# A change to a kernel

A Trainium2 kernel in raw Bass. Each change is traced through the code before it is run; then its result is given, and at the end why.

## The inputs

From the reference program:

~~~python
D_MODEL = 1024
BATCH = 1
SEQ = 256
DEPTH = 2
GRID_W = 64
Q_BLOCK = 128
EPS = 1e-6
MIN_FORGET = 1e-20
A_HEADS = 6
A_KV_HEADS = 2
A_GROUP = A_HEADS // A_KV_HEADS
A_HEAD_DIM = 64
A_AXIS_DIM = A_HEAD_DIM // 2
ROPE_THETA = 10000.0
A_WIDTH = A_HEADS * A_HEAD_DIM
A_KV_WIDTH = A_KV_HEADS * A_HEAD_DIM
B_HEADS = 4
B_HEAD_DIM = 48
B_V_DIM = 2 * B_HEAD_DIM
B_QK_WIDTH = B_HEADS * 2 * B_HEAD_DIM
B_WIDTH = B_HEADS * B_V_DIM
C_HEADS = 4
C_KEY_DIM = 64
C_VAL_DIM = 64
C_KEY_WIDTH = C_HEADS * C_KEY_DIM
C_VAL_WIDTH = C_HEADS * C_VAL_DIM
C_CHUNK = 16
D_MIX = A_WIDTH + B_WIDTH + C_VAL_WIDTH
IN_SPLITS = (A_WIDTH, A_KV_WIDTH, A_KV_WIDTH,
             B_QK_WIDTH, B_QK_WIDTH, B_WIDTH,
             C_KEY_WIDTH, C_KEY_WIDTH, C_KEY_WIDTH, C_VAL_WIDTH, C_VAL_WIDTH)
IN_COLS = A_WIDTH + 2 * A_KV_WIDTH + 2 * B_QK_WIDTH + B_WIDTH + 3 * C_KEY_WIDTH + 2 * C_VAL_WIDTH
D_FF = 2816
CONV_W = 3
HEAD_DIM = 64
D_MIX_2 = D_MODEL
D_FF_2 = 2752
NEG_INF = -1e30
def setup_inputs(seed=0):
    out = dict(first_inputs(seed))
    for name, value in second_inputs(seed + 1).items():
        if name != "x":
            out[name + "_2"] = value
    return out
def setup_inputs(seed=0):
    import zlib
    import numpy as np
    out = dict(_drawn_inputs(seed))
    spreads = {}
    factors = {'a_q_norm': 8.0,
     'a_k_norm': 8.0,
     'b_q_norm': 4.32,
     'b_k_norm': 4.499,
     'b_sub_norm': 4.035,
     'c_lb_logits': 3.246,
     'c_out_norm': 6.294,
     'conv_b': 3.641,
     'ev_conv_b_2': 4.69,
     'ev_ln_g_2': 3.803,
     'ev_ln_b_2': 22.419,
     'ev_q_norm_g_2': 8.0,
     'ev_k_norm_g_2': 8.0,
     'ev_sinks_2': 200.0,
     'od_q_norm_g_2': 8.0,
     'od_k_norm_g_2': 8.0,
     'od_pool_scale_2': 9.214}
    for name, (base, spread) in spreads.items():
        noise = np.random.default_rng([zlib.crc32(name.encode()), seed]).standard_normal(out[name].shape)
        drawn = base * np.exp(spread * noise) if base else spread * noise
        out[name] = __import__('jax').numpy.asarray(drawn.astype(out[name].dtype))
    for name, factor in factors.items():
        out[name] = (out[name] * factor).astype(out[name].dtype)
    return out
~~~

## The kernel

This version passes the check below. Parts that the changes do not touch are left out, as marked.

~~~python
import math
import numpy as np
P = 128
D = 1024
SEQ = 256
DC = D // P
FC = 22
KD = FC // 2
RING = 4
EPS = 1e-6
LOWEST = -3.0e38
PHASES = [("mix1", 0), ("ffn1", 0), ("mix1", 1), ("ffn1", 1), ("ffn2", 0), ("even", 0),
          ("ffn2", 1), ("ffn2", 2), ("odd", 0), ("ffn2", 3)]
IN_UNITS = {"mix1": 26, "even": 14, "odd": 16}
UNITS = {"mix1": 26 + 8, "even": 14 + 8, "odd": 16 + 8, "ffn1": 2 * FC + 16, "ffn2": 2 * FC - 1 + 16}
# ... lines 16 to 29 left out
ROW_LAM, ROW_SUB, ROW_CON, ROW_SINK, NROW = 0, 384, 384 + 768, 384 + 768 + 512, 384 + 768 + 512 + 8
# ... lines 31 to 70 left out
def build_program(nc, xin, wa, wb, prm_d, row_d, const_d, bias_d, mask_d, pw_d, out):
# ... lines 72 to 77 left out
    NPH = len(PHASES)
    U0 = [sum(UNITS[k] for k, _ in PHASES[:n]) for n in range(NPH + 1)]
    NU = U0[-1]
    is_mix = [k in IN_UNITS for k, _ in PHASES]
# ... lines 82 to 89 left out
    with ctx:
        def sb(name, shape, dt=f32, c=ctx):
            return c.enter_context(nc.sbuf_tensor(name, shape, dt))
        def sem(name):
            return ctx.enter_context(nc.semaphore(name))
        raw = sb("raw", [P, RING, KD * P])
        wh = sb("wh", [P, RING, KD * P], r32)
        wl = sb("wl", [P, RING, KD * P], r32)
        x = sb("x", [P, DC * SEQ])
        hx = sb("hx", [P, 2, DC * SEQ], r32)
        hh, hl = hx[:, 0, :], hx[:, 1, :]
        mx = sb("mx", [P, 2, DC * SEQ], r32)
        mh, ml = mx[:, 0, :], mx[:, 1, :]
# ... lines 103 to 108 left out
        sq = sb("sq", [P, 2 * SEQ])
        acc = sb("acc", [P, SEQ])
# ... lines 111 to 132 left out
        gb = [ctx.enter_context(nc.psum_tensor(f"gb{n}", [P, 512], f32)) for n in range(4)]
        mb = [ctx.enter_context(nc.psum_tensor(f"mb{n}", [P, 512], f32)) for n in range(4)]
        atf = at[:, :, :, :].rearrange("p a b c -> p (a b c)")
# ... lines 136 to 149 left out
        def mc(buf, c, n=1):
            return buf[:, c * SEQ:(c + n) * SEQ]
# ... lines 152 to 166 left out
        s_sqx = sem("x_chunk_squared")
        s_hi, s_lo, s_pe = sem("w_hi_ready"), sem("w_lo_ready"), sem("unit_multiplied")
# ... lines 169 to 171 left out
        s_acc, s_ss, s_lg = sem("squares_summed"), sem("x_sum_ready"), sem("x_log_ready")
# ... lines 173 to 176 left out
        s_ko = sem("out_chunk_multiplied")
        s_eps, s_ini, s_inie = sem("eps_set"), sem("start_values"), sem("start_exps")
        NAMES = ("qk_squared qk_sums qk_log qk_rsd qk_normed v_transposed v_tokens scores maxima exps "
                 "probs probs_turned probsT attn_out mix_hi mix_lo").split()
        OWN = {"mix1": ("rotated roped attn_copied mix_psum mix_sbuf gate_sigs gates_ready k_packed level_scores diag_copied level_copied totals q_up k_up stats "
                        "stats_log stats_rsd c_copied").split(),
               "even": "sigmoids diagonals operands taps_multiplied convolved ln_operand ln_sum ln_log ln_rsd ln_out ln_sig".split(), "odd": ["mix_psum", "pooled"]}
        M = {n: {w: sem(f"{k}{l}_{w}") for w in NAMES + OWN[k]}
             for n, (k, l) in enumerate(PHASES) if k in IN_UNITS}
        def norm_gain(n):
            kind, l = PHASES[n]
            return {"mix1": ("n1", 8 * l), "ffn1": ("nf", 8 * l), "even": ("n2", 8), "odd": ("n2", 32),
                    "ffn2": ("n2", 8 * (0, 2, 3, 5)[l % 4])}[kind]
        def qk_groups(kind, l):
            if kind == "mix1":
# ... lines 192 to 196 left out
        V_GROUPS = {"mix1": [(M1_AV, 1, 0), (M1_CG, 2, 768), (M1_CV, 2, 512), (M1_BV, 2, 128), (M1_BV + 2, 1, 384)],
                    "even": [(8, 1, 0)], "odd": [(0, 2, 0), (2, 2, 256)]}
        def heads(kind):
            if kind == "mix1":
# ... lines 201 to 203 left out
                              -(2.0 ** (-2.0 * (h + 1))) * 48 ** 0.5, 128 + 96 * h, 96, None, 0, h=h) for h in range(4)])
            if kind == "even":
                return [Head([(10 + c, 9, 64 * g)], 64, 1.0, 64 * g, 64, 4 + c, 64 * g, sink=c + 4 * g)
                        for c in range(4) for g in range(2)]
            return [Head([(4 + 2 * (h // 2), 5 + 2 * (h // 2), 64 * (h % 2))], 64, 1.0, 64 * h, 64, h // 2, 64 * (h % 2), cnt=True)
# ... lines 209 to 214 stand in the diff
        W = {"mix1": [(1, "sqr", 0), (2, "sum", 0), (2, "norm", 0), (3, "sqr", 1), (4, "sum", 1), (4, "norm", 1),
                      (5, "rotate", 0), (5, "rope", 0), (6, "turn", 0), (7, "rotate", 1), (7, "rope", 1),
                      (9, "attn", 0), (10, "attn", 1), (11, "attn", 2), (12, "attn", 3), (13, "attn", 4), (13, "gates", 0),
                      (14, "attn", 5), (16, "level", 0), (17, "turn", 1), (17, "level", 1), (18, "turn", 2),
                      (18, "level", 2), (19, "level", 3), (19, "turn", 3), (20, "level", 4), (20, "turn", 4), (20, "sqr", 2),
# ... lines 220 to 228 stand in the diff
                      (7, "conv", 9), (8, "taps", 3), (8, "conv", 10), (8, "diag", 4), (9, "turn", 0), (9, "convolved", 0),
                      (9, "conv", 11), (9, "diag", 5), (10, "diag", 6), (11, "sqr", 0), (11, "diag", 7), (12, "sum", 0),
                      (12, "norm", 0), (12, "sqr", 1), (12, "taps", 4), (13, "attn", 0), (13, "sum", 1), (13, "norm", 1),
                      (13, "sqr", 2), (13, "taps", 5), (14, "attn", 1), (14, "sum", 2), (14, "norm", 2), (14, "attn", 2),
                      (14, "taps", 6), (14, "attn", 3), (14, "taps", 7), (14, "attn", 4), (14, "convolved", 1),
                      (14, "attn", 5), (14, "ln", 0), (14, "ln", 1), (14, "attn", 6), (14, "ln", 2), (14, "attn", 7),
                      (14, "attn", 8), (14, "kout", 0), (14, "ln", 3), (14, "attn", 9), (14, "ln", 4),
                      (14, "kout", 1), (14, "attn", 10), (14, "ln", 5), (14, "ksplit", 0), (14, "attn", 11), (14, "ksplit", 1)],
             "odd": [(2, "turn", 0), (4, "turn", 1), (5, "sqr", 0), (6, "sum", 0), (6, "norm", 0), (7, "sqr", 1), (8, "sum", 1),
                     (8, "norm", 1), (8, "attn", 0), (9, "sqr", 2), (9, "attn", 1), (10, "sum", 2), (10, "norm", 2),
                     (10, "attn", 2), (11, "sqr", 3), (11, "attn", 3), (12, "sum", 3), (12, "norm", 3), (12, "attn", 4),
                     (13, "attn", 5), (14, "attn", 6), (14, "pool", 0), (15, "attn", 7), (15, "pool", 1), (16, "attn", 8),
                     (16, "kout", 0), (16, "pool", 2), (16, "attn", 9), (16, "kout", 1), (16, "pool", 3), (16, "ksplit", 0),
                     (16, "attn", 10), (16, "kout", 2), (16, "ksplit", 1), (16, "attn", 11), (16, "ksplit", 2)]}
        def outputs(kind, what, t):
            if what == "attn":
# ... lines 245 to 248 left out
            return {"post": 3, "pool": 1}.get(what, 0)
# ... lines 250 to 257 left out
        def sums_of(o):
            return gb[o % 4][:, o // 4 * SEQ:(o // 4 + 1) * SEQ]
        INIT_STEP = 8
        def bank_of(kind, u):
            if kind == "even":
                return u % 3
            return u % 4 if kind != "mix1" or u < 13 else u % 2
        def taps_of(part):
            return range(8 * part, min(31, 8 * part + 8))
        def freed_by(kind, u):
            return max([v + 1 for v in range(u) if bank_of(kind, v) == bank_of(kind, u)] + [0])
# ... lines 269 to 274 left out
        def placed(kind, what):
            return sum(w == what for _, w, _ in W[kind])
        K0 = [(DC - 1) * sum(is_mix[:n]) for n in range(NPH)]
# ... lines 278 to 281 left out
        def _(sp):
# ... lines 283 to 294 left out
            def load(i, slot, src, width):
                if not isinstance(i, int) or i >= RING:
                    sp.wait_ge(s_lo, i - (RING - 1))
                sp.dma_start(raw[:, slot, 0:width], src).then_inc(s_raw[slot], 16)
            for n, (kind, l) in enumerate(PHASES):
                if is_mix[n]:
# ... lines 301 to 303 left out
                    for u in range(UNITS[kind]):
                        i = U0[n] + u
# ... lines 306 to 308 left out
                else:
                    with sp.Fori(0, UP[kind] // 4) as it:
                        for j in range(4):
                            i = U0[n] + j
                            load(it * 4 + i, i % RING, AP(wa.tensor, it * (4 * P * DC * P) + (na + j) * (P * DC * P),
                                                          [[DC * P, P], [1, DC * P]]), DC * P)
                    for u in range(UP[kind] // 4 * 4, UP[kind]):
                        load(U0[n] + u, (U0[n] + u) % RING, wa[na + u, :, :], DC * P)
                    na += UP[kind]
                    with sp.Fori(0, 4) as it:
                        for j in range(4):
                            i = U0[n] + UP[kind] + j
# ... lines 321 to 323 left out
            for c in range(DC):
                sp.wait_ge(s_xo, DC * (NPH - 1) + c + 1)
# ... lines 326 to 328 left out
        def _(pool):
            steps = [0]
            def link(ins):
                steps[0] += 1
                ins.then_inc(s_pch, 1)
                pool.wait_ge(s_pch, steps[0])
            nc.gpsimd.memset(gs[:, :, :], 0.0).then_inc(s_eps, 1)
            nc.gpsimd.memset(eps[:, :], EPS).then_inc(s_eps, 1)
            def norm(n):
                for c in range(DC):
                    pool.wait_ge(s_xo, DC * (n - 1) + c + 1)
                    xc = x[:, c * SEQ:(c + 1) * SEQ]
# ... lines 341 to 348 stand in the diff
                            ins.then_inc(s_acc, 1)
            def square(m, n, g, group):
                c, gains, _ = group
                w = len(gains) * SEQ
                pool.wait_ge(s_y, Y0[n] + c + len(gains))
                if g >= 1:
                    pool.wait_ge(m["qk_normed"], g)
                nc.gpsimd.tensor_tensor(sq[:, 0:w], yc(c, len(gains)), yc(c, len(gains)), ALU.mult).then_inc(m["qk_squared"], 1)
            def key_level(m, b):
# ... lines 358 to 366 left out
                for hp in range(2):
                    kv = view(kk[:, hp, 0, 0:1], [[2 * w, nblk // 2], [SEQ + w, 2], [1, w]])
                    tot = view(src[:, 3 * hp + 1, 1:2], [[2, nblk // 2], [step - 1, 2], [0, w]])
                    ins = nc.gpsimd.tensor_tensor(kv, kv, tot, ALU.mult)
                ins.then_inc(m["k_up"], 1)
# ... lines 372 to 379 left out
            def pool_chunk(m, c, n):
# ... lines 381 to 385 left out
                link(nc.gpsimd.tensor_copy(qqf[:, 8:8 + SEQ], yc(12 + c)))
                for k in range(c + 1):
                    a, b = bufs[k % 2], bufs[(k + 1) % 2]
                    link(nc.gpsimd.tensor_tensor(b[:, 8:8 + SEQ], a[:, 8:8 + SEQ], a[:, 8 - 2 ** k:8 - 2 ** k + SEQ], ALU.add))
                p, sums = atf[:, c * SEQ:(c + 1) * SEQ], bufs[(c + 1) % 2]
                nc.gpsimd.tensor_tensor(p[:, 0:16], sums[:, 8:24], con[:, C_INV + 16 * c:C_INV + 16 * (c + 1)], ALU.mult)
                inv = con[:, C_INV + 16 * c + 15:C_INV + 16 * c + 16]
                link(nc.gpsimd.tensor_tensor(p[:, 16:SEQ], sums[:, 24:8 + SEQ], view(inv, [[0, SEQ - 16]]), ALU.mult))
                nc.gpsimd.tensor_tensor(p, p, yc(12 + c), ALU.subtract).then_inc(m["pooled"], 1)
            for n, (kind, l) in enumerate(PHASES):
                if n:
                    norm(n)
                if is_mix[n]:
                    for _, what, g in W[kind]:
                        if what == "sqr":
                            square(M[n], n, g, qk_groups(kind, l)[g])
# ... lines 402 to 420 left out
        def _(act):
            def split(i, slot, nt, loaded):
                act.wait_ge(s_raw[slot], loaded)
                if not isinstance(i, int) or i >= RING:
                    act.wait_ge(s_pe, i - (RING - 1))
                nc.scalar.activation(wh[:, slot, 0:nt * P], raw[:, slot, 0:nt * P], ACT.Copy).then_inc(s_hi, 1)
            def split_next(i):
                if i < NU:
                    split(i, i % RING, k_tiles(i), 16 * (i // RING + 1))
            def gain_hi(n, c):
                if n < NPH:
                    if n:
                        act.wait_ge(s_xo, c + (DC * (n - 1) + 1))
                    gain, g0 = norm_gain(n)
                    g = PRM[gain] + g0
                    if isinstance(c, int):
                        part, at0 = slice(c * SEQ, (c + 1) * SEQ), slice(g + c, g + c + 1)
# ... lines 438 to 447 stand in the diff
                nc.scalar.activation(rstd[:, :], rstd[:, :], ACT.Exp, scale=-0.5).then_inc(s_rs, 1)
            def softmax_exp(m, hs, t):
                h = hs[t]
                for k in range(len(h.rows)):
                    r = row0(hs, t) + k
# ... lines 453 to 455 left out
                    for qt in range(2):
# ... lines 457 to 460 left out
                        ins = nc.scalar.activation(pr[:, r % 6, cs], src, ACT.Exp, bias=small[:, o:o + 1], scale=h.d ** -0.5,
                                                   accum_out=acc_out)
                    if h.sink is not None:
                        for qt in range(2):
                            o = 2 * (r % 4) + qt
                            ins = nc.scalar.activation(small[:, 24 + o:25 + o], row[:, ROW_SINK + h.sink:ROW_SINK + h.sink + 1],
                                                       ACT.Exp, bias=small[:, o:o + 1])
                    ins.then_inc(m["exps"], 1)
            def pack_keys(m, v):
# ... lines 470 to 476 left out
                for hp in range(2):
                    ins = nc.scalar.activation(kc[v % 2][:, hp, :].rearrange("p (a b c) -> p a b c", b=2, c=w),
                                               view(kk[:, hp, 0, 0:1], [[2 * w, SEQ // (2 * w)], [SEQ + w, 2], [1, w]]),
                                               ACT.Copy)
                ins.then_inc(m["k_packed"], 1)
# ... lines 482 to 502 left out
            def do(what, g, m, n, kind, l):
                if what == "sum":
# ... lines 505 to 507 left out
                    nc.scalar.activation(sq[:, 0:w], MISC[:, 0:w], ACT.Ln, bias=eps[:, 0:1], scale=1.0 / d).then_inc(m["qk_log"], 1)
                    act.wait_ge(m["qk_log"], g + 1)
                    nc.scalar.activation(sq[:, 0:w], sq[:, 0:w], ACT.Exp, scale=-0.5).then_inc(m["qk_rsd"], 1)
# ... lines 511 to 516 left out
                elif what == "gates":
                    act.wait_ge(s_y, Y0[n] + M1_CG + 2)
                    nc.scalar.activation(atf[:, 0:8 * SEQ], yc(M1_CQ, 8), ACT.Sigmoid).then_inc(m["gate_sigs"], 1)
                    roots()
                elif what == "level":
                    if g == 0:
                        pack_keys(m, 1)
                        act.wait_ge(m["level_scores"], 1)
                        for b in range(2):
                            nc.scalar.activation(square_blocks(b), level_bank(gb[2 + b]), ACT.Copy).then_inc(m["diag_copied"], 1)
                    elif g < NL:
                        pack_keys(m, g + 1)
                    elif g == NL + 1:
                        act.wait_ge(m["level_scores"], NL + 2)
                        for b in range(2):
                            nc.scalar.activation(cross_blocks(b), level_bank(gb[2 + b]), ACT.Copy).then_inc(m["diag_copied"], 1)
                elif what == "cout":
                    act.wait_ge(m["mix_psum"], 1)
                    nc.scalar.activation(tmo[:, :, 384:640], pair(gb[2][:, :]), ACT.Copy).then_inc(m["c_copied"], 1)
                elif what == "post":
# ... lines 537 to 540 left out
                    for k, (c, w) in enumerate([(3, 2), (5, 2), (7, 1)]):
                        act.wait_ge(m["mix_psum"], k + 2)
                        nc.scalar.activation(mc(mh, c, w), mb[(0, 1, 3)[k]][:, 0:w * SEQ], ACT.Copy).then_inc(m["mix_hi"], 1)
                elif what == "sig":
                    act.wait_ge(s_y, Y0[n] + 2 * g + 2)
                    nc.scalar.activation(yc(2 * g + 1), yc(2 * g + 1), ACT.Sigmoid).then_inc(m["sigmoids"], 1)
                    if g == 3:
                        roots()
# ... lines 549 to 554 left out
                elif what == "convolved":
                    c = 2 * g + 1
                    act.wait_ge(m["taps_multiplied"], 4 * g + 4)
                    nc.scalar.activation(yc(2 * c), gb[3][:, 0:SEQ], ACT.Identity, bias=col("ecb", c)).then_inc(m["convolved"], 1)
# ... lines 559 to 563 left out
                elif what == "ln" and g == 4:
# ... lines 565 to 567 left out
                    for c in range(4):
                        act.wait_ge(m["ln_sig"], c + 1)
                        nc.scalar.activation(mc(mh, c), yc(2 * c + 1), ACT.Copy).then_inc(m["mix_hi"], 1)
                elif what == "ksplit":
                    split_next(U0[n] + IN_UNITS[kind] + g + RING)
                elif what == "pool":
                    act.wait_ge(m["mix_psum"], g + 1)
                    nc.scalar.activation(mc(mh, 4 + g), MISC[:, 0:SEQ], ACT.Copy, scale=col("ps", g)).then_inc(m["mix_hi"], 1)
            def mixer(n, kind, l):
                m, nin = M[n], IN_UNITS[kind]
                for u in range(nin + 1):
                    if u < nin:
                        split_next(U0[n] + u + RING)
                    if n == 0 and u == INIT_STEP:
                        act.wait_ge(s_ini, 1)
                        nc.scalar.activation(par[:, 8:16], par[:, 0:8], ACT.Exp).then_inc(s_inie, 1)
                    for what, g in plan(kind, u):
                        do(what, g, m, n, kind, l)
                for r in range(placed(kind, "ksplit"), LATE):
# ... lines 587 to 594 stand in the diff
                    p, i = it * 2 + (F + j), it * 4 + (U + 2 * j)
                    def ahead(k):
                        if last:
                            split_next(i + k + RING)
                        else:
                            b = U + 2 * j + k + RING
# ... lines 601 to 603 left out
                    if both:
                        act.wait_ge(s_pe, i + 1)
                        nc.scalar.activation(low[0:HALF, j, 0, :], gb[2 * j][0:HALF, SEQ:2 * SEQ], ACT.Copy).then_inc(s_gl, 1)
                        nc.scalar.activation(low[HALF:P, j, 1, :], gb[2 * j][HALF:P, SEQ:2 * SEQ], ACT.Copy).then_inc(s_vl, 1)
# ... lines 608 to 613 left out
                    if not conv:
                        act.wait_ge(s_pe, i + 1)
                        nc.scalar.activation(low[:, j, 0, :], gb[2 * j][:, SEQ:2 * SEQ], ACT.Copy).then_inc(s_gl, 1)
# ... lines 617 to 629 left out
                    act.wait_ge(s_pe, i + 2)
                    nc.scalar.activation(low[:, j, 1, :], gb[2 * j + 1][:, SEQ:2 * SEQ], ACT.Copy).then_inc(s_vl, 1)
# ... lines 632 to 669 left out
            for c in range(DC):
                nc.scalar.activation(mc(atf, c), mc(x, c), ACT.Square).then_inc(s_sqx, 1)
# ... lines 672 to 680 left out
        def _(dve):
            steps = [0]
            def link(ins):
                steps[0] += 1
                ins.then_inc(s_dch, 1)
                dve.wait_ge(s_dch, steps[0])
            def link_second(ins):
                steps[0] += 1
                ins.then_inc(s_dch, 1)
                dve.wait_ge(s_dch, steps[0] - 1)
            def split(i, slot, nt):
                dve.wait_ge(s_hi, i + 1)
                nc.vector.tensor_tensor(wl[:, slot, 0:nt * P], raw[:, slot, 0:nt * P], wh[:, slot, 0:nt * P].bitcast(f32),
                                        ALU.subtract).then_inc(s_lo, 1)
            def split_next(i):
                if i < NU:
                    split(i, i % RING, k_tiles(i))
            def gain_lo(n, c):
                if n < NPH:
# ... lines 700 to 706 left out
                    nc.vector.scalar_tensor_tensor(out=hl[:, part], in0=x[:, part], scalar=prm[:, at0],
                                                   in1=hh[:, part].bitcast(f32), op0=ALU.mult, op1=ALU.subtract).then_inc(s_hl, 1)
# ... lines 709 to 739 left out
            def norm(n):
                dve.wait_ge(s_rs, n + 1)
            def head_norm(m, g, kind, l):
                c, gains, _ = qk_groups(kind, l)[g]
                dve.wait_ge(m["qk_rsd"], g + 1)
                for k, (name, at0) in enumerate(gains):
                    gain = col(name, at0) if name != "bq" else bqs[:, 4 * l + (c - M1_B) // 2:4 * l + (c - M1_B) // 2 + 1]
                    ins = nc.vector.scalar_tensor_tensor(out=yc(c + k), in0=yc(c + k), scalar=gain,
                                                         in1=sq[:, k * SEQ:(k + 1) * SEQ], op0=ALU.mult, op1=ALU.mult)
                ins.then_inc(m["qk_normed"], 1)
            def rope(m, g):
# ... lines 751 to 756 left out
                nc.vector.tensor_tensor(yv, yv, tmp, ALU.add).then_inc(m["roped"], 1)
# ... lines 758 to 775 left out
            def convolve(m, c, part):
# ... lines 777 to 790 left out
                if part == 3:
                    nc.vector.tensor_tensor(val, val, gate, ALU.add).then_inc(m["ln_operand"], 1)
# ... lines 793 to 797 left out
            def layer_norm(m, g):
# ... lines 799 to 811 left out
                elif g == 5:
                    done = before("even", "ln", 4)
                    for c in range(4):
                        dve.wait_ge(m["mix_hi"], done + c + 1)
                        nc.vector.tensor_tensor(mc(ml, c), yc(2 * c + 1), mc(mh, c).bitcast(f32), ALU.subtract).then_inc(m["mix_lo"], 1)
# ... lines 817 to 869 left out
            def level(m, v):
# ... lines 871 to 875 left out
                for k in range(2):
                    nc.vector.copy_predicated(square_blocks(k), view(msk[:, b, 0:1], [[0, 2], [0, 2], [1, P]]),
                                              level_bank(gb[2 + k])).then_inc(m["level_copied"], 1)
                if b >= 1:
                    dve.wait_ge(m["totals"], b)
                for hp in range(2):
                    qv = view(qq[:, hp, 0, 0:1], [[2 * w, nblk // 2], [SEQ + w, 2], [1, w]])
                    tot = view(src[:, 3 * hp, 1:2], [[2, nblk // 2], [src.shape[-1] - 1, 2], [0, w]])
                    ins = nc.vector.tensor_tensor(qv, qv, tot, ALU.mult)
                ins.then_inc(m["q_up"], 1)
            def attention(m, kind, hs, t, l):
# ... lines 887 to 890 left out
                if outputs(kind, "attn", t):
                    j = (t - 4) // 2
                    c = hs[t - 4].chunk
                    dve.wait_ge(m["mix_hi"], before(kind, "attn", t) + 1)
                    nc.vector.tensor_tensor(mc(ml, c), mb[3][:, (j % 2) * SEQ:(j % 2 + 1) * SEQ],
                                            mc(mh, c).bitcast(f32), ALU.subtract).then_inc(m["mix_lo"], 1)
            def out_norms(m, l):
# ... lines 898 to 923 left out
                for g, (c, w) in enumerate([(3, 2), (5, 2), (7, 1)]):
                    dve.wait_ge(m["mix_hi"], done + g + 1)
                    nc.vector.tensor_tensor(mc(ml, c, w), mb[(0, 1, 3)[g]][:, 0:w * SEQ],
                                            mc(mh, c, w).bitcast(f32), ALU.subtract).then_inc(m["mix_lo"], 1)
            def do(what, g, m, n, kind, l):
                if what == "norm":
# ... lines 930 to 938 left out
                elif what == "attn":
# ... lines 940 to 942 left out
                elif what == "post":
# ... lines 944 to 946 left out
                elif what == "ksplit":
                    split_next(U0[n] + IN_UNITS[kind] + g + RING)
                elif what == "pool":
                    dve.wait_ge(m["mix_hi"], before(kind, "pool", g) + 1)
                    nc.vector.scalar_tensor_tensor(out=mc(ml, 4 + g), in0=MISC[:, 0:SEQ], scalar=col("ps", g),
                                                   in1=mc(mh, 4 + g).bitcast(f32), op0=ALU.mult, op1=ALU.subtract).then_inc(m["mix_lo"], 1)
            def mixer(n, kind, l):
                m, nin = M[n], IN_UNITS[kind]
                dve.wait_ge(s_tab, T0[n])
                for u in range(nin + 1):
                    if u < nin:
                        dve.wait_ge(s_pe, U0[n] + u + 1)
                        nc.vector.tensor_tensor(yc(u), gb[bank_of(kind, u)][:, 0:SEQ], rstd[:, :], ALU.mult).then_inc(s_y, 1)
                        split_next(U0[n] + u + RING)
# ... lines 961 to 964 left out
                for r in range(placed(kind, "ksplit"), LATE):
                    split_next(U0[n] + nin + r + RING)
                for o in range(DC + 1):
                    if o < DC - 1:
                        dve.wait_ge(s_ko, K0[n] + o + 1)
                    elif o == DC - 1:
                        dve.wait_ge(s_pe, U0[n + 1])
                    if o < DC:
                        xc = x[:, o * SEQ:(o + 1) * SEQ]
# ... lines 974 to 981 stand in the diff
                    p, i = it * 2 + (F + j), it * 4 + (U + 2 * j)
                    val, t = gb[2 * j + 1], tap[:, j, :]
                    def ahead(k):
                        if last:
                            split_next(i + k + RING)
# ... lines 987 to 989 left out
                    if both:
                        gate, t = gs[0:HALF, j, 1:SEQ + 1], tap[0:HALF, j, :]
                        dve.wait_ge(s_gl, it * 2 + (B0[n] + j + 1))
                        nc.vector.tensor_tensor(gate, gb[2 * j][0:HALF, 0:SEQ], low[0:HALF, j, 0, :], ALU.add).then_inc(s_gadd, 1)
# ... lines 994 to 998 left out
                        nc.vector.tensor_tensor(gu[0:HALF, j, :], gb[2 * j][HALF:P, 0:SEQ], low[HALF:P, j, 1, :],
                                                ALU.add).then_inc(s_vadd, 1)
# ... lines 1001 to 1005 left out
                    if not conv:
                        dve.wait_ge(s_gl, it * 2 + (B0[n] + j + 1))
                        nc.vector.tensor_tensor(gate, gb[2 * j][:, 0:SEQ], low[:, j, 0, :], ALU.add).then_inc(s_gadd, 1)
# ... lines 1009 to 1011 left out
                    else:
                        dve.wait_ge(s_pe, i + 1)
                        nc.vector.tensor_tensor(gate, gb[2 * j][:, 0:SEQ], rstd[:, :], ALU.mult).then_inc(s_gs, 1)
# ... lines 1015 to 1017 left out
                        nc.vector.scalar_tensor_tensor(out=t, in0=gs[:, j, 0:SEQ], scalar=w0, in1=t,
                                                       op0=ALU.mult, op1=ALU.add).then_inc(s_c1, 1)
                        dve.wait_ge(s_c1, it * 2 + (C + j + 1))
                        nc.vector.scalar_tensor_tensor(out=t, in0=gs[:, j, 2:SEQ + 2], scalar=w2, in1=t,
                                                       op0=ALU.mult, op1=ALU.add).then_inc(s_conv, 1)
# ... lines 1023 to 1026 left out
                    nc.vector.tensor_tensor(gu[:, j, :], val[:, 0:SEQ], low[:, j, 1, :], ALU.add).then_inc(s_vadd, 1)
# ... lines 1028 to 1031 left out
                def down(it, j, last):
# ... lines 1033 to 1039 left out
                    dve.wait_ge(s_pe, it * 4 + (b + 2))
                    xc = x[:, ds(it * (2 * SEQ) + j * SEQ, SEQ)]
                    nc.vector.scalar_tensor_tensor(out=xc, in0=gb[j][:, 0:SEQ], scalar=1.0 if conv else 0.5, in1=xc,
                                                   op0=ALU.mult, op1=ALU.add).then_inc(s_xa, 1)
                    dve.wait_ge(s_xa, it * 2 + (X0[n] + j + 1))
                    nc.vector.scalar_tensor_tensor(out=xc, in0=gb[j][:, SEQ:2 * SEQ], scalar=1.0 if conv else 0.5, in1=xc,
                                                   op0=ALU.mult, op1=ALU.add).then_inc(s_xo, 1)
# ... lines 1047 to 1072 left out
            for n, (kind, l) in enumerate(PHASES):
                norm(n)
                if is_mix[n]:
# ... lines 1076 to 1079 left out
        def _(pe):
            def tiles(i, slot, bank, nt, rhs_h, rhs_l, start, stop, ready=None):
                pe.wait_ge(s_lo, i + 1)
                for k in range(nt):
                    if ready is not None:
                        ready(k)
                    a, b = wh[:, slot, k * P:(k + 1) * P], wl[:, slot, k * P:(k + 1) * P]
                    nc.tensor.matmul(bank, a, rhs_h(k), start=start and k == 0, stop=False)
                    nc.tensor.matmul(bank, a, rhs_l(k), start=False, stop=False)
                    last = nc.tensor.matmul(bank, b, rhs_h(k), start=False, stop=stop and k == nt - 1)
                last.then_inc(s_pe, 1)
            def joined(i, slot, bank, nt, both, high, start, stop, ready=None):
                pe.wait_ge(s_lo, i + 1)
                for k in range(nt):
                    if ready is not None:
                        ready(k)
                    a, b = wh[:, slot, k * P:(k + 1) * P], wl[:, slot, k * P:(k + 1) * P]
                    if k < nt - 1:
                        nc.tensor.matmul(bank[:, :], a, both(k), start=start and k == 0, stop=False)
                        nc.tensor.matmul(bank[:, 0:SEQ], b, high(k), start=False, stop=False)
                    else:
                        nc.tensor.matmul(bank[:, 0:SEQ], b, high(k), start=False, stop=False)
                        last = nc.tensor.matmul(bank[:, :], a, both(k), start=False, stop=stop)
                last.then_inc(s_pe, 1)
            def norm(n):
                if n == 0:
                    pe.wait_ge(s_one, 16)
                    for c in range(DC):
                        pe.wait_ge(s_sqx, c + 1)
                        last = nc.tensor.matmul(MISC[:, 0:SEQ], ones, mc(atf, c), start=c == 0, stop=c == DC - 1)
                    last.then_inc(s_ss, 1)
                    return
                pe.wait_ge(s_acc, n)
                nc.tensor.matmul(MISC[:, 0:SEQ], ones, acc[:, :], start=True, stop=True).then_inc(s_ss, 1)
            def both_h(k):
                return view(mc(hh, k), [[DC * SEQ, 2], [1, SEQ]])
            def first_unit(n):
                i = U0[n]
                if n:
                    pe.wait_ge(s_xo, DC * n - 1)
                def ready(k):
                    pe.wait_ge(s_hl, DC * n + k + 1)
                if PHASES[n][0] == "ffn2":
# ... lines 1123 to 1129 stand in the diff
                    pe.wait_ge(*reader[0])
                reader[0] = (sem, value)
            def level(m, v, n):
                if v == 0:
                    pe.wait_ge(m["gates_ready"], 1)
                    pe.wait_ge(s_y, Y0[n] + 13)
# ... lines 1136 to 1145 left out
                for i in range(2):
                    for h in range(4):
                        hp, b0 = h // 2, 64 * (h % 2)
                        part = slice(b0, b0 + 64)
                        o = gb[2 + h % 2][:, (2 * hp + i) * P:(2 * hp + i + 1) * P]
# ... lines 1151 to 1164 left out
            def scores(m, kind, l, hs, t):
                need = max(group_of(kind, l, c) for qc, kc_, _ in hs[t].rows for c in (qc, kc_))
                pe.wait_ge(m["qk_normed"], need + 1)
                if kind == "mix1":
# ... lines 1169 to 1188 left out
            def attend(m, kind, hs, t):
                h = hs[t]
                groups = V_GROUPS[kind]
                pe.wait_ge(m["v_tokens"], 1 if kind == "mix1" and h.chunk is not None else len(groups))
# ... lines 1193 to 1203 left out
                else:
                    j = t // 2
                    if j >= 1 and t % 2 == 0:
                        pe.wait_ge(m["mix_lo"], before(kind, "attn", 2 * j + 3) + 1)
# ... lines 1208 to 1211 left out
            def do(what, g, m, n, kind, l):
                if what == "sum":
# ... lines 1214 to 1216 left out
                    nc.tensor.matmul(MISC[:, 0:w], con[:, C_BLK:C_BLK + P], sq[:, 0:w], start=True, stop=True).then_inc(m["qk_sums"], 1)
# ... lines 1218 to 1242 left out
                elif what == "cout":
# ... lines 1244 to 1246 left out
                    for tile in range(2):
                        for h in range(4):
                            for s in range(2):
                                last = nc.tensor.matmul(gb[2][:, tile * SEQ + 64 * h:tile * SEQ + 64 * (h + 1)],
# ... lines 1251 to 1253 left out
                elif what == "post":
                    pe.wait_ge(m["mix_sbuf"], 1)
                    pe.wait_ge(s_y, Y0[n] + IN_UNITS[kind])
# ... lines 1257 to 1263 left out
                elif what == "taps":
# ... lines 1265 to 1269 left out
                    for k in taps_of(g % 4):
                        last = nc.tensor.matmul(gb[3][:, 0:SEQ], dg[:, k, :], operand[c][:, k:k + SEQ], start=k == 0, stop=k == 30)
# ... lines 1272 to 1284 left out
                    last.then_inc(m["ln_sum"], 1)
                elif what == "kout":
                    out_rows(m, n, kind, g)
                elif what == "pool":
                    pe.wait_ge(m["pooled"], g + 1)
                    take_misc(m["mix_lo"], before(kind, "pool", g) + 1)
# ... lines 1291 to 1305 stand in the diff
                    pe.wait_ge(s_y, Y0[n] + IN_UNITS[kind])
# ... lines 1307 to 1314 stand in the diff
                for u in range(nin + 1):
                    i = U0[n] + u
                    if u == 0:
                        first_unit(n)
# ... lines 1319 to 1325 stand in the diff
                    out_rows(m, n, kind, r)
                for r in range(LATE, DC):
                    operands_of(m, n, kind, r)
                for o in range(DC):
# ... lines 1330 to 1340 stand in the diff
                    for k in range(units):
                        i = it * 4 + (U + 2 * j + k)
                        if first and j + k == 0:
                            first_unit(n)
                            continue
                        if not first and k == 0:
                            pe.wait_ge(s_gu, it * 2 + (F + j - 1))
                        slot, bank = (U + 2 * j + k) % RING, gb[2 * j + k]
# ... lines 1349 to 1355 stand in the diff
                    for j in range(2):
                        up(it, j, False)
                for p in range(UP[kind] // 4 * 2, FC):
                    up(p // 2, p % 2, False, min(2, UP[kind] - 2 * p))
                def down(it, j, first):
                    for k in range(2):
                        b = U + UP[kind] + 2 * j + k
                        if not first and k == 0:
                            pe.wait_ge(s_xo, it * 2 + (DC * n + j - 1))
                        joined(it * 4 + b, b % RING, gb[j], KD,
                               lambda c: view(mc(guh, k * KD + c), [[FC * SEQ, 2], [1, SEQ]]),
                               lambda c: mc(guh, k * KD + c), k == 0, k == 1,
                               (lambda c: pe.wait_ge(s_gul, F + k * KD + c + 1)) if first and j == 0 else None)
# ... lines 1369 to 1374 left out
            for n, (kind, l) in enumerate(PHASES):
                if is_mix[n]:
# ... lines 1377 to 1379 left out
def units_of(w):
    k, n = w.shape
    return w.reshape(k // P, P, n // P, P).transpose(2, 1, 0, 3).reshape(n // P, P, k)
def up_units(gate, val):
    whole = gate.shape[1] // P * P
    g, v = units_of(gate[:, :whole]), units_of(val[:, :whole])
    units = np.stack([g, v], 1).reshape(2 * g.shape[0], P, -1)
    if whole < gate.shape[1]:
        units = np.concatenate([units, units_of(np.concatenate([gate[:, whole:], val[:, whole:]], 1))], 0)
    return units
def down_units(w):
# ... lines 1391 to 1397 stand in the diff
    return np.concatenate([a, np.zeros(shape, a.dtype)], axis)
def per_chunk(v):
    return v.reshape(-1, P).T
def kernel(**inputs):
    import concourse.bacc as _bacc
    from concourse import mybir as _mybir
    from concourse.bass_utils import run_bass_kernel_spmd as _run
    a = {k: np.asarray(v) for k, v in inputs.items()}
    ff = FC * P
    def m1_columns(w):
        c = np.split(w, np.cumsum([384, 128, 128, 384, 384, 384, 256, 256, 256, 256]), axis=1)
        aq, ak, av, bq, bk, bv, cq, cf, cb, cv, cg = c
        aq = aq.reshape(D, 2, 3, 64).transpose(0, 2, 1, 3).reshape(D, 384)
        bq, bk = (pad_to(t.reshape(D, 8, 48), 64, 2).reshape(D, 512) for t in (bq, bk))
        bqk = np.stack([bq.reshape(D, 4, P), bk.reshape(D, 4, P)], 2).reshape(D, 1024)
        return np.concatenate([aq, ak, av, cq, cf, cb, cg, cv, bv, bqk], 1)
    def m1_rows(w):
        return np.concatenate([w[:384].reshape(2, 3, 64, D).transpose(1, 0, 2, 3).reshape(384, D), w[384:]], 0)
    def ev_columns(w):
        val, gate, q, k, v = np.split(w, np.cumsum([512, 512, 512, 128]), axis=1)
        q = q.reshape(D, 2, 4, 64).transpose(0, 2, 1, 3).reshape(D, 512)
        vg = np.stack([val.reshape(D, 4, P), gate.reshape(D, 4, P)], 2).reshape(D, 1024)
        return np.concatenate([vg, v, k, q], 1)
    def od_columns(w):
        q, k, v, u = np.split(w, 4, axis=1)
        qk = np.stack([q.reshape(D, 4, P), k.reshape(D, 4, P)], 2).reshape(D, 1024)
        return np.concatenate([v, qk, u], 1)
    def ev_rows(w):
        return np.concatenate([w[:512], w[512:].reshape(2, 4, 64, D).transpose(1, 0, 2, 3).reshape(512, D)], 0)
    wa, wb = [], []
    for kind, l in PHASES:
        if kind == "mix1":
# ... lines 1430 to 1432 left out
        elif kind == "odd":
# ... lines 1434 to 1441 left out
    def both_heads(g):
        return np.concatenate([g, g])[:, None]
# ... lines 1444 to 1456 left out
    ins = {
# ... lines 1458 to 1461 left out
    ins = {f"in_{k}": np.ascontiguousarray(v) for k, v in ins.items()}
# ... lines 1463 to 1469 left out
~~~

## The check

Each version is built for the chip and then run in the instruction-level simulator with its race detector on. The run must end, and the outputs must be finite and agree with the reference within bounds. A version can fail by a data race, a semaphore race, a deadlock, NaN or inf, wrong values, a read of memory that it has not written, or a refusal by the build. The simulator fills memory that was never written with NaN and refuses most reads of bytes that still belong to an earlier tile.

## Change 1, to the kernel above

~~~diff
--- before.py
+++ after.py
@@ -209,6 +209,11 @@
                     for h in range(8)]
         OUT_CHUNKS = {"mix1": [0, 1, 2, 3, 4, 5, 6, 7], "even": [4, 5, 6, 0, 1, 2, 3, 7], "odd": [0, 4, 1, 5, 6, 2, 7, 3]}
         LATE = DC - 3
+        SUM_AT = 4
+        LATE_ROWS = DC - LATE
+        SPLIT_BEHIND = {3: LATE, 6: LATE + 1, 7: LATE + 2}
+        ACT_SQUARES = (1, 3, 5, 7)
+        SQ0 = [DC + len(ACT_SQUARES) * sum(is_mix[:n - 1]) if n else 0 for n in range(NPH)]
         def row0(hs, t):
             return sum(len(h.rows) for h in hs[:t])
         NL = len(LEVELS)
@@ -220,9 +225,7 @@
                       (21, "level", 5), (21, "sum", 2), (21, "norm", 2), (22, "level", 6), (22, "sqr", 3), (23, "level", 7),
                       (23, "sum", 3), (23, "attn", 6), (23, "norm", 3), (24, "level", 8), (24, "sqr", 4), (25, "sum", 4),
                       (25, "norm", 4), (25, "attn", 7), (25, "sqr", 5), (26, "cout", 0), (26, "sum", 5), (26, "norm", 5)] +
-                     [(26, "attn", t) for t in range(8, 12)] +
-                     [(26, "kout", 0), (26, "attn", 12), (26, "attn", 13), (26, "ksplit", 0), (26, "kout", 1), (26, "kout", 2),
-                      (26, "post", 0)],
+                     [(26, "attn", t) for t in range(8, 14)] + [(26, "kout", 0), (26, "kout", 1), (26, "kout", 2), (26, "post", 0)],
              "even": [(1, "sig", 0), (1, "diag", 0), (2, "conv", 0), (2, "diag", 1), (3, "sig", 1), (3, "operand", 0),
                       (3, "conv", 1), (3, "diag", 2), (4, "conv", 2), (4, "diag", 3), (5, "sig", 2), (5, "taps", 0),
                       (5, "conv", 3), (6, "taps", 1), (6, "conv", 8), (7, "sig", 3), (7, "taps", 2), (7, "operand", 1),
@@ -341,8 +344,13 @@
                     if c == 0:
                         link(nc.gpsimd.tensor_tensor(acc[:, :], xc, xc, ALU.mult))
                     else:
-                        link(nc.gpsimd.tensor_tensor(sq[:, 0:SEQ], xc, xc, ALU.mult))
-                        ins = nc.gpsimd.tensor_tensor(acc[:, :], acc[:, :], sq[:, 0:SEQ], ALU.add)
+                        square = sq[:, 0:SEQ]
+                        if is_mix[n - 1] and c in ACT_SQUARES:
+                            pool.wait_ge(s_sqx, SQ0[n] + ACT_SQUARES.index(c) + 1)
+                            square = mc(atf, c)
+                        else:
+                            link(nc.gpsimd.tensor_tensor(square, xc, xc, ALU.mult))
+                        ins = nc.gpsimd.tensor_tensor(acc[:, :], acc[:, :], square, ALU.add)
                         if c < DC - 1:
                             link(ins)
                         else:
@@ -438,10 +446,14 @@
                     else:
                         part, at0 = ds(c * SEQ, SEQ), ds(c + g, 1)
                     nc.scalar.activation(hh[:, part], x[:, part], ACT.Copy, scale=prm[:, at0]).then_inc(s_hh, 1)
+            def square_x(n, c):
+                if n < NPH and c in ACT_SQUARES:
+                    nc.scalar.activation(mc(atf, c), x[:, c * SEQ:(c + 1) * SEQ], ACT.Square).then_inc(s_sqx, 1)
             def roots():
                 nc.scalar.preload_act_table_set("natural_log_exp_and_others")
             def norm(n):
-                roots()
+                if n == 0 or PHASES[n - 1][0] not in ("mix1", "odd"):
+                    roots()
                 act.wait_ge(s_ss, n + 1)
                 nc.scalar.activation(rstd[:, :], MISC[:, 0:SEQ], ACT.Ln, bias=eps[:, 0:1], scale=1.0 / D).then_inc(s_lg, 1)
                 act.wait_ge(s_lg, n + 1)
@@ -587,8 +599,9 @@
                     split_next(U0[n] + nin + r + RING)
                 for o in range(DC):
                     gain_hi(n + 1, o)
-                for r in range(LATE, DC):
-                    split_next(U0[n] + nin + r + RING)
+                    square_x(n + 1, o)
+                    if o in SPLIT_BEHIND:
+                        split_next(U0[n] + nin + SPLIT_BEHIND[o] + RING)
             def feed_forward(n, kind, l):
                 F, C, U, conv = F0[n], G0[n], U0[n], kind == "ffn1"
                 def up(it, j, last, both=False):
@@ -974,8 +987,8 @@
                         nc.vector.tensor_tensor(xc, sums_of(o), xc, ALU.add).then_inc(s_xo, 1)
                     if o >= 1:
                         gain_lo(n + 1, o - 1)
-                for r in range(LATE, DC):
-                    split_next(U0[n] + nin + r + RING)
+                        if o - 1 in SPLIT_BEHIND:
+                            split_next(U0[n] + nin + SPLIT_BEHIND[o - 1] + RING)
             def feed_forward(n, kind, l):
                 F, C, U, conv = F0[n], G0[n], U0[n], kind == "ffn1"
                 def up(it, j, last, both=False):
@@ -1123,7 +1136,10 @@
                     joined(i, i % RING, gb[0], DC, both_h, lambda k: mc(hh, k), True, True, ready)
                 else:
                     tiles(i, i % RING, gb[0][:, 0:SEQ], DC, lambda k: mc(hh, k), lambda k: mc(hl, k), True, True, ready)
-                norm(n)
+                if n == 0:
+                    norm(n)
+            def sum_within(n):
+                return lambda k: norm(n) if k == SUM_AT else None
             reader = [None]
             def take_misc(sem, value):
                 if reader[0] is not None:
@@ -1291,15 +1307,22 @@
                     nc.tensor.matmul(MISC[:, 0:SEQ], poolw[:, g, :], atf[:, g * SEQ:(g + 1) * SEQ], start=True,
                                      stop=True).then_inc(m["mix_psum"], 1)
             def operands_of(m, n, kind, r):
-                pe.wait_ge(s_lo, U0[n] + IN_UNITS[kind] + r + 1)
                 pe.wait_ge(m["mix_lo"], (4, 4, 5, 5, 6)[r - 3] if kind == "mix1" and r >= 3 else r + 1)
             def out_block(n, kind, r, o):
-                c, slot = OUT_CHUNKS[kind][r], (U0[n] + IN_UNITS[kind] + r) % RING
-                a, b = wh[:, slot, o * P:(o + 1) * P], wl[:, slot, o * P:(o + 1) * P]
+                k = (o * LATE_ROWS + r - LATE) % DC if r >= LATE else o
+                unit = LATE + (o * LATE_ROWS + r - LATE) // DC if r >= LATE else r
+                c, slot = OUT_CHUNKS[kind][r], (U0[n] + IN_UNITS[kind] + unit) % RING
+                if k == 0:
+                    pe.wait_ge(s_lo, U0[n] + IN_UNITS[kind] + unit + 1)
+                a, b = wh[:, slot, k * P:(k + 1) * P], wl[:, slot, k * P:(k + 1) * P]
                 bank = sums_of(o)
                 nc.tensor.matmul(bank, a, mc(mh, c), start=r == 0 and o < 4, stop=False, skip_group_check=True)
                 nc.tensor.matmul(bank, a, mc(ml, c), start=False, stop=False, skip_group_check=True)
-                return nc.tensor.matmul(bank, b, mc(mh, c), start=False, stop=r == DC - 1, skip_group_check=True)
+                last = nc.tensor.matmul(bank, b, mc(mh, c), start=False, stop=r == DC - 1, skip_group_check=True)
+                if k == DC - 1:
+                    last.then_inc(s_pe, 1)
+                elif r == DC - 1:
+                    last.then_inc(s_ko, 1)
             def out_rows(m, n, kind, r):
                 operands_of(m, n, kind, r)
                 if r == 0:
@@ -1307,8 +1330,7 @@
                     if kind == "mix1":
                         pe.wait_ge(m["c_copied"], 1)
                 for o in range(DC):
-                    last = out_block(n, kind, r, o)
-                last.then_inc(s_pe, 1)
+                    out_block(n, kind, r, o)
             def mixer(n, kind, l):
                 m, nin = M[n], IN_UNITS[kind]
                 reader[0] = (s_lg, n + 1)
@@ -1319,7 +1341,8 @@
                     elif u < nin:
                         if freed_by(kind, u):
                             pe.wait_ge(s_y, Y0[n] + freed_by(kind, u))
-                        tiles(i, i % RING, gb[bank_of(kind, u)][:, 0:SEQ], DC, lambda k: mc(hh, k), lambda k: mc(hl, k), True, True)
+                        tiles(i, i % RING, gb[bank_of(kind, u)][:, 0:SEQ], DC, lambda k: mc(hh, k), lambda k: mc(hl, k), True, True,
+                              sum_within(n) if n and u == 1 else None)
                     for what, g in plan(kind, u):
                         do(what, g, m, n, kind, l)
                 for r in range(placed(kind, "kout"), LATE):
@@ -1330,11 +1353,7 @@
                     if o >= 4:
                         pe.wait_ge(s_xo, DC * n + o - 3)
                     for r in range(LATE, DC):
-                        last = out_block(n, kind, r, o)
-                        if o == DC - 1:
-                            last.then_inc(s_pe, 1)
-                        elif r == DC - 1:
-                            last.then_inc(s_ko, 1)
+                        out_block(n, kind, r, o)
             def feed_forward(n, kind, l):
                 F, U = F0[n], U0[n]
                 def up(it, j, first, units=2):
@@ -1349,7 +1368,8 @@
                         if kind == "ffn1" and k == 0:
                             tiles(i, slot, bank[:, 0:SEQ], DC, lambda c: mc(hh, c), lambda c: mc(hl, c), True, True)
                         else:
-                            joined(i, slot, bank, DC, both_h, lambda c: mc(hh, c), True, True)
+                            joined(i, slot, bank, DC, both_h, lambda c: mc(hh, c), True, True,
+                                   sum_within(n) if first and j + k == 1 else None)
                 for j in range(2):
                     up(0, j, True)
                 with pe.Fori(1, UP[kind] // 4) as it:
@@ -1391,7 +1411,9 @@
     u = units_of(w)
     return u.reshape(DC, P, 2, KD * P).transpose(0, 2, 1, 3).reshape(2 * DC, P, KD * P)
 def row_units(w, order):
-    return w.reshape(DC, P, D)[order]
+    r = w.reshape(DC, P, DC, P)[order]
+    late = r[DC - 3:].transpose(2, 0, 1, 3).reshape(3, DC, P, P).transpose(0, 2, 1, 3)
+    return np.concatenate([r[:DC - 3], late], 0).reshape(DC, P, D)
 def pad_to(a, n, axis):
     shape = list(a.shape)
     shape[axis] = n - shape[axis]
~~~

### Trace

1. Hunks in order.
   - Constants: `SUM_AT`, `LATE_ROWS`, `SPLIT_BEHIND`, `ACT_SQUARES` and the `s_sqx` bases `SQ0`.
   - `W["mix1"]`: attn 12 and 13 move ahead of kout 0 to 2, and its one ksplit goes.
   - GpSimd `norm`: chunks 1, 3, 5, 7 after a mixer come from `atf`.
   - ScalarE: new `square_x` (reads `x`, writes `atf`, increments `s_sqx`); `roots()` becomes conditional.
   - ScalarE and VectorE tails: three splits each move inside the chunk loop (`wh`, `wl`, `s_hi`, `s_lo`).
   - PE: `norm(n)` moves into unit 1 (`MISC`, `s_acc`, `s_ss`).
   - PE: late out-blocks are repacked (`s_lo`, `s_pe`, `s_ko`).
   - Host `row_units`: matching layout.

2. Late packing. With LATE = 5 the late index is `o*3 + r - 5`, running 0 to 23; k is that mod 8 and the unit is 5 plus that over 8.
   - o=0: k 0, 1, 2 in unit 5. o=2: indices 6, 7, 8, so r=6 ends unit 5 and r=7 opens unit 6 at k=0.
   - o=5: indices 15, 16, 17, so r=5 ends unit 6 and r=6 opens unit 7. o=7: 21, 22, 23, so r=7 ends unit 7.
   - The `s_lo` wait at `k == 0` falls once per unit, ahead of its first read.
   - For r < 5, k = o and the unit is r, so the wait is at o=0 and the increment at o=7, as before.

3. Host side. `r` is [row, p, o, col]. `r[5:].transpose(2,0,1,3)` is [o, row, p, col], and `reshape(3, 8, P, P)` splits the flat index o*3+row into unit and k. The last transpose gives [unit, p, k, col], which is what `wh[:, slot, k*P:...]` reads. `order` is applied first, matching `OUT_CHUNKS[kind][r]`. The numbers agree.

4. Does any increment get lost, since `elif r == DC - 1` yields to `k == DC - 1`? For r=7, k runs 2, 5, 0, 3, 6, 1, 4, 7 over o, so only o=7 meets k=7. `s_ko` gets 7 per mixer, matching `K0` (DC-1 each), and VectorE uses `s_pe >= U0[n+1]` for o=7. Units 5, 6, 7 raise `s_pe` in order at o=2, 5, 7.

5. Can the moved splits deadlock? Split r=5 fills global unit nin+9, the next phase's unit 1, with `s_pe >= i - 3`, meaning unit nin+5 multiplied: PE at o=2.
   - ScalarE does it after `gain_hi(n+1, 3)`, which already needs `s_xo` of chunk 3, so PE is past o=3.
   - r=6 sits behind o=6 and needs unit 6, finished at o=5. r=7 sits behind o=7 and needs unit 7, finished at o=7, which the `s_xo` of chunk 7 already implies.
   - VectorE does r=5 in its iteration o=4, after adding chunk 4. PE at o=7 waits only for `s_xo` of chunk 3, and that add is issued earlier.
   - SP loads of nin+9 need lo of nin+5, done earlier: in the `range(placed(...), LATE)` loop for mix1, at the planned `ksplit` 1 for even and odd. No cycle.

6. Removal of mix1's ksplit: `placed` becomes 0, so the loop covers r=0 to 4 (units nin+4 to nin+8). kout 0 to 2 need units nin to nin+2, split during the input units. Row 4 needs nin+4, whose slot is freed by kout 0. PE's kout 0 to 2 precede `post` in program order and need `mix_lo` 1 to 3, which attention supplies by `(t - 4) // 2`; post makes the rest. The order of mix outputs, attn before post, is unchanged. kout only moves later relative to attn.

7. `s_xo` and late banks: `sums_of(o)` shares a bank with o-4, and PE still waits `s_xo >= DC*n + o - 3` before o >= 4. VectorE's read of the other half has then finished, so no bank collision arises there.

8. Moved PE `norm`. Earlier it sat between units 0 and 1, and its `s_acc` wait implied every `s_xo`. Now unit 1's first four k steps run before it. After a feed-forward phase, the last `down` uses `gb[1]` (j=1, chunk 7), while `first_unit` waits only for `s_xo >= DC*n - 1`. Can unit 1 write `gb[1]` under VectorE's read?
   - Unit 0's `ready` waits `s_hl >= DC*n + k + 1`, up to k=7. That is `gain_lo` of chunk 7, reading `hh` made by `gain_hi`, and `gain_hi` waits `s_xo` of chunk 7, incremented by the very instruction that last reads `gb[1]`.
   - PE passes unit 0 before unit 1, so the read is complete. This also covers `gb[2]` and `gb[3]` after a mixer, where chunk 7 sits in `gb[3]`.

9. Does holding `norm` inside unit 1 deadlock? ScalarE's `norm` waits `s_ss`, and unit 1 needs its split first. Every phase splits RING units ahead within itself: a mixer ends with r=7, the next phase's unit 3, and the feed-forward helpers use `i + k + RING`. The definition of `down`'s split on ScalarE is left out; the counts require it to cover the next units 0 to 3 there. VectorE's unit 0 product waits for rstd, and PE needs no `s_y` before unit 1 ends, units 0 and 1 being in `gb[0]` and `gb[1]`. GpSimd reaches `s_acc` from `s_xo` and `s_sqx`, both issued in the preceding phase.

10. `MISC`'s definition is left out. mix1's input units use all of `gb` while `sum` uses `MISC`, so it lies outside those banks. The Trainium skill's PSUM page says a starting matmul clears written-bits over its whole 2 KiB bank; unit 1's group is in `gb[1]`, so its bits survive. `reader[0] = (s_lg, n + 1)` still guards later `MISC` uses, none of which precede unit 1. For feed-forward the callback is passed once, at `first and j + k == 1`, always through `joined`. For n=0 `first_unit` still calls it.

11. `square_x` writes `atf` chunks 1, 3, 5, 7. Are old readers finished? `gain_hi` just before waited `s_xo` of that chunk, hence `s_ko` (or the final `s_pe`), hence all earlier PE matmuls, which the skill's TensorE page says complete in program order. PE's pooling and attention reads are therefore done, and VectorE's and GpSimd's uses fed the mix operands consumed there.
    - Its read of `x` precedes the next write of `x`: VectorE's next phase first waits `s_rs` from the same ScalarE queue, behind the squares.

12. GpSimd's counts: base 8 from the start squares. n=1: `is_mix[:0]` sums to 0, waits 9 to 12. n=3: 12, waits 13 to 16. n=6: two earlier mixers, 16, waits 17 to 20. n=9: three, 20, waits 21 to 24. Only ScalarE increments, in order.
    - `acc` stays chained by `link`; c=7 still raises `s_acc`. The local `square` shadows the helper only inside `norm`.
    - Next writes into `atf` come in a later mixer, behind `s_acc`, `s_ss` and `s_rs`.
    - `atf` is SBUF, legal for GpSimd, and already fed the same `ones` matmul as `acc`.

13. Dropped `roots()`: after mix1 the last functions are Exp, Ln, Copy and Square, with the set loaded after the gates; after odd the set comes from that phase's own norm. The skill's ScalarE page puts a load before activations that need one, and the dropped call is a preload only.

14. Weighing: the riskiest new access is unit 1 writing `gb[1]` ahead of the `s_acc` wait, closed by `pe.wait_ge(s_hl, DC * n + k + 1)` reaching chunk 7. The `atf` squares are closed by `act.wait_ge(s_xo, ...)` and the `s_sqx` wait. Counts, layout and splits agree. The forecast is a pass, with residual doubt in left-out lines.

Verdict before the run: it passes the check (chance of passing: 88 in 100).

### Result

The version failed with a data race.

~~~text
PsumBankConflict: PSUM bank conflict (core 0): Activation READ(mb2) and the earlier PE WRITE(mb2) both use PSUM bank 6, partitions 0-31, and nothing orders them: the earlier instruction is PE instruction #4601 and engine Activation is only synchronized with PE instructions through #4584.
Prior Instruction I-10959 :  PE Matmult wait:S[squares_summed]>=4 out=[dt.float32@mb2_set:[[512, 128], [1, 256]]] in=[dt.float32@acc_set:[[256, 128], [1, 256]], dt.float32@con_set+256:[[1088, 128], [1, 128]]] start_tensor_calc=True stop_tensor_calc=True tile_size=(128, 128) tile_position=(0, 0)  update:S[x_sum_ready]++1
Current Instruction I-2802 : ACT Activation wait:S[x_sum_ready]>=5 out=[dt.float32@rstd_set:[[256, 128], [1, 256]]] in=[dt.float32@mb2_set:[[512, 128], [1, 256]], dt.float32@eps_set:[[1, 128], [1, 1]], 0.0009765625, 0] func=ActivationFunctionType.Ln  update:S[x_log_ready]++1
~~~

## Trying a fix

The message sets a PE matmul into `mb2` (PE #4601, waiting `squares_summed` >= 4, raising `x_sum_ready`) against ScalarE's Ln, which waits `x_sum_ready` >= 5. Both belong to phase 4, `("ffn2", 0)`. ScalarE is synchronized only through PE #4584.

The added line `sum_within(n) if first and j + k == 1 else None)` matches twice: j=0, k=1 and j=1, k=0. For `ffn1` the second case goes through `tiles` without the callback; for `ffn2` it goes through `joined`. Two sums lie eight matmuls plus eight apart, hence 4584 + 17 = 4601. The first raises the count to 5, and nothing orders the second against Ln. Step 10 wrongly counted one call.

The repair must choose unit 1 alone. `2 * j + k` is the unit's index; the mixer's `u == 1` is already unique.

~~~diff
--- before.py
+++ after.py
@@ -1370,5 +1370,5 @@
                         else:
                             joined(i, slot, bank, DC, both_h, lambda c: mc(hh, c), True, True,
-                                   sum_within(n) if first and j + k == 1 else None)
+                                   sum_within(n) if first and 2 * j + k == 1 else None)
                 for j in range(2):
                     up(0, j, True)
~~~

`2 * j + k == 1` holds only for j=0, k=1, so every phase sums once and raises `s_ss` once; Ln's wait for n + 1 then counts its own matmul. The `ffn1` phases keep the call they had. The patch brings no new wait or storage. What remains is a fault hidden behind phase 4, in the later mixers' moved splits or squares, or in left-out lines; the counts traced for those agree, so a pass is likely. Chance of passing: 88 in 100.

The patched version passed the check.

The run confirms the cause: with the sum chosen by unit index, the check passes through the later `ffn2` phases too; the patched version was not run on a chip. The patch cures the fault and adds no order. It gives up nothing of the change: in every phase after the first, the sum still runs inside unit 1. The printed code shows no other place to mend. The other hunks passed together; none was tested alone.

## Why change 1 failed

The rule is in the code: ScalarE's read of `MISC` waits for `s_ss >= n + 1`, which orders it after one `norm(n)` per phase. A further write would have to be ordered against that read, and its increment counted in the later waits. Before the change the call stood in `first_unit`, reached once per phase; its test `first and j + k == 0` holds for one pair only, since a sum of 0 has one solution and a sum of 1 has two.

A chip can be harmed (not run). The Trainium skill's PSUM page makes an overlapping write and read of one bank and quadrant an error. The extra increment would also leave `s_ss` at 6 after phase 4, so phase 5's wait for 6 could be met before its own sum.

The trace in hindsight. Step 10 is the false one: "For feed-forward the callback is passed once, at `first and j + k == 1`, always through `joined`." It took the condition to name one unit and did not enumerate j and k over the printed `for j in range(2)`. A count of `s_ss` raised per phase, 1, 1, 1, 1, then 2, against `act.wait_ge(s_ss, n + 1)` would have shown it.

Step 14 inherited the miss and named `gb[1]` as the riskiest access; the fault was on `MISC`. Step 12 counted `s_sqx` phase by phase, and the same was not done for `s_ss`. The packing, split and square counts of steps 2 to 5 and 12 recount correctly.

To carry over. When a once-per-phase instruction with a semaphore increment moves into a loop behind a condition on loop indices such as `j + k == 1`, list every set of indices that meets it for each kind, and recount the semaphore against its absolute wait.
